# A change to a kernel

A Trainium2 kernel in Tile. Each change is traced through the code before it is run; then its result is given, and at the end why.

## The reference

~~~python
import jax, jax.numpy as jnp
from jax import lax
import numpy as np
D_MODEL = 1024
BATCH = 1
SEQ = 512
DEPTH = 1
GRID_W = 64
EPS = 1e-6
NEG_INF = -1e30
NA_HEADS = 8
NA_HEAD_DIM = 64
NA_WIN_H = 8
NA_WIN_W = 16
NA_QBLOCK_W = 16
NA_BAND_W = NA_QBLOCK_W + NA_WIN_W
NA_WIDTH = NA_HEADS * NA_HEAD_DIM
MLA_HEADS = 8
MLA_QK_NOPE = 64
MLA_QK_ROPE = 32
MLA_V_DIM = 64
MLA_Q_LORA = 256
MLA_KV_LORA = 128
MLA_QBLOCK = 128
MLA_WIDTH = MLA_HEADS * MLA_V_DIM
ROPE_THETA = 10000.0
MIX_WIDTH = NA_WIDTH + MLA_WIDTH
D_IN = 3 * NA_WIDTH + MLA_Q_LORA + MLA_KV_LORA + MLA_QK_ROPE
D_FF = 2816
kernel_name = "hybrid_na_mla_macaron_block"
def rms_norm(x, g):
    xf = x.astype(jnp.float32)
    y = xf * lax.rsqrt(jnp.mean(xf * xf, axis=-1, keepdims=True) + EPS)
    return (y * g.astype(jnp.float32)).astype(x.dtype)
def swiglu(h, w_gu, w_down):
    gate, up = jnp.split(h @ w_gu, 2, axis=-1)
    return (jax.nn.silu(gate) * up) @ w_down
def grid_rope_tables(seq):
    t = jnp.arange(seq)
    row = (t // GRID_W).astype(jnp.float32)
    col = (t % GRID_W).astype(jnp.float32)
    n_freq = MLA_QK_ROPE // 4
    inv_freq = 1.0 / (ROPE_THETA ** (jnp.arange(n_freq, dtype=jnp.float32) / n_freq))
    ang = jnp.concatenate([row[:, None] * inv_freq[None, :], col[:, None] * inv_freq[None, :]], axis=-1)
    return jnp.cos(ang), jnp.sin(ang)
def apply_rope(x, cos, sin):
    xf = x.astype(jnp.float32)
    x1, x2 = jnp.split(xf, 2, axis=-1)
    return jnp.concatenate([x1 * cos - x2 * sin, x2 * cos + x1 * sin], axis=-1).astype(x.dtype)
def neighbourhood_attention(q, k, v, rpb):
    B, S, H, D = q.shape
    R = S // GRID_W
    KH = min(NA_WIN_H, R)
    NCB = GRID_W // NA_QBLOCK_W
    rows = jnp.arange(R)
    row_start = jnp.clip(rows - KH // 2, 0, R - KH)
    key_rows = row_start[:, None] + jnp.arange(KH)
    c0 = jnp.arange(NCB) * NA_QBLOCK_W
    band_start = jnp.clip(c0 - NA_WIN_W // 2, 0, GRID_W - NA_BAND_W)
    key_cols = band_start[:, None] + jnp.arange(NA_BAND_W)
    q_cols = c0[:, None] + jnp.arange(NA_QBLOCK_W)
    win_start = jnp.clip(q_cols - NA_WIN_W // 2, 0, GRID_W - NA_WIN_W)
    kc = key_cols[:, None, :]
    col_mask = (kc >= win_start[..., None]) & (kc < win_start[..., None] + NA_WIN_W)
    row_off = key_rows - rows[:, None] + (NA_WIN_H - 1)
    col_off = jnp.clip(kc - q_cols[:, :, None] + (NA_WIN_W - 1), 0, 2 * NA_WIN_W - 2)
    bias = rpb.astype(jnp.float32)[:, row_off[:, None, None, :, None], col_off[None, :, :, None, :]]
    bias = bias.transpose(1, 2, 0, 3, 4, 5)
    bias = jnp.where(col_mask[:, None, :, None, :], bias, NEG_INF)
    qg = q.reshape(B, R, NCB, NA_QBLOCK_W, H, D)
    ridx = key_rows[:, None, :, None]
    cidx = key_cols[None, :, None, :]
    kg = k.reshape(B, R, GRID_W, H, D)[:, ridx, cidx]
    vg = v.reshape(B, R, GRID_W, H, D)[:, ridx, cidx]
    s = jnp.einsum('brnqhd,brnijhd->brnhqij', qg, kg).astype(jnp.float32) * (D ** -0.5)
    s = s + bias[None]
    sh = s.shape
    p = jax.nn.softmax(s.reshape(sh[:-2] + (sh[-2] * sh[-1],)), axis=-1).reshape(sh)
    o = jnp.einsum('brnhqij,brnijhd->brnqhd', p.astype(v.dtype), vg)
    return o.reshape(B, S, H * D)
def latent_attention(c_q, c_kv, k_rope, q_norm_g, w_uq, kv_norm_g, w_ukv, cos, sin):
    B, S, _ = c_q.shape
    H = MLA_HEADS
    q = (rms_norm(c_q, q_norm_g) @ w_uq).reshape(B, S, H, MLA_QK_NOPE + MLA_QK_ROPE)
    q_nope, q_rot = jnp.split(q, [MLA_QK_NOPE], axis=-1)
    kv = (rms_norm(c_kv, kv_norm_g) @ w_ukv).reshape(B, S, H, MLA_QK_NOPE + MLA_V_DIM)
    k_nope, v = jnp.split(kv, [MLA_QK_NOPE], axis=-1)
    q_rot = apply_rope(q_rot, cos[:, None, :], sin[:, None, :])
    k_rot = apply_rope(k_rope, cos, sin)
    scale = (MLA_QK_NOPE + MLA_QK_ROPE) ** -0.5
    nqb = S // MLA_QBLOCK
    def block(args):
        qn, qr = args
        s = (jnp.einsum('bqhd,bkhd->bhqk', qn, k_nope)
             + jnp.einsum('bqhd,bkd->bhqk', qr, k_rot)).astype(jnp.float32) * scale
        p = jax.nn.softmax(s, axis=-1)
        return jnp.einsum('bhqk,bkhd->bqhd', p.astype(v.dtype), v)
    qn_b = q_nope.reshape(B, nqb, MLA_QBLOCK, H, MLA_QK_NOPE).swapaxes(0, 1)
    qr_b = q_rot.reshape(B, nqb, MLA_QBLOCK, H, MLA_QK_ROPE).swapaxes(0, 1)
    o = lax.map(block, (qn_b, qr_b))
    return o.swapaxes(0, 1).reshape(B, S, H * MLA_V_DIM)
def setup_inputs(seed: int = 0) -> dict:
    key = jax.random.key(seed)
    ks = iter(jax.random.split(key, 32))
    def w(shape, fan_in):
        return jax.random.normal(next(ks), shape, jnp.float32) * (fan_in ** -0.5)
    def gain(n):
        return 1.0 + 0.05 * jax.random.normal(next(ks), (DEPTH, n), jnp.float32)
    L = DEPTH
    return {
        "x": jax.random.normal(next(ks), (BATCH, SEQ, D_MODEL), jnp.float32),
        "ffn1_pre_g": gain(D_MODEL),
        "ffn1_w_gu": w((L, D_MODEL, 2 * D_FF), D_MODEL),
        "ffn1_w_down": w((L, D_FF, D_MODEL), D_FF),
        "ffn1_post_g": gain(D_MODEL),
        "mix_pre_g": gain(D_MODEL),
        "w_in": w((L, D_MODEL, D_IN), D_MODEL),
        "na_rpb": 0.1 * jax.random.normal(next(ks), (L, NA_HEADS, 2 * NA_WIN_H - 1, 2 * NA_WIN_W - 1), jnp.float32),
        "mla_q_norm_g": gain(MLA_Q_LORA),
        "mla_w_uq": w((L, MLA_Q_LORA, MLA_HEADS * (MLA_QK_NOPE + MLA_QK_ROPE)), MLA_Q_LORA),
        "mla_kv_norm_g": gain(MLA_KV_LORA),
        "mla_w_ukv": w((L, MLA_KV_LORA, MLA_HEADS * (MLA_QK_NOPE + MLA_V_DIM)), MLA_KV_LORA),
        "na_out_norm_g": gain(NA_WIDTH),
        "mla_out_norm_g": gain(MLA_WIDTH),
        "w_out": w((L, MIX_WIDTH, D_MODEL), MIX_WIDTH),
        "mix_post_g": gain(D_MODEL),
        "ffn2_pre_g": gain(D_MODEL),
        "ffn2_w_gu": w((L, D_MODEL, 2 * D_FF), D_MODEL),
        "ffn2_w_down": w((L, D_FF, D_MODEL), D_FF),
        "ffn2_post_g": gain(D_MODEL),
    }
def reference(x, ffn1_pre_g, ffn1_w_gu, ffn1_w_down, ffn1_post_g, mix_pre_g, w_in, na_rpb,
              mla_q_norm_g, mla_w_uq, mla_kv_norm_g, mla_w_ukv, na_out_norm_g, mla_out_norm_g,
              w_out, mix_post_g, ffn2_pre_g, ffn2_w_gu, ffn2_w_down, ffn2_post_g):
    B, S, _ = x.shape
    cos, sin = grid_rope_tables(S)
    split_at = [NA_WIDTH, 2 * NA_WIDTH, 3 * NA_WIDTH,
                3 * NA_WIDTH + MLA_Q_LORA, 3 * NA_WIDTH + MLA_Q_LORA + MLA_KV_LORA]
    h = x
    for l in range(DEPTH):
        f = swiglu(rms_norm(h, ffn1_pre_g[l]), ffn1_w_gu[l], ffn1_w_down[l])
        h = h + 0.5 * rms_norm(f, ffn1_post_g[l])
        z = rms_norm(h, mix_pre_g[l]) @ w_in[l]
        q_na, k_na, v_na, c_q, c_kv, k_rope = jnp.split(z, split_at, axis=-1)
        hs = (B, S, NA_HEADS, NA_HEAD_DIM)
        o_na = neighbourhood_attention(q_na.reshape(hs), k_na.reshape(hs), v_na.reshape(hs), na_rpb[l])
        o_mla = latent_attention(c_q, c_kv, k_rope, mla_q_norm_g[l], mla_w_uq[l],
                                 mla_kv_norm_g[l], mla_w_ukv[l], cos, sin)
        mixed = jnp.concatenate([rms_norm(o_na, na_out_norm_g[l]),
                                 rms_norm(o_mla, mla_out_norm_g[l])], axis=-1) @ w_out[l]
        h = h + rms_norm(mixed, mix_post_g[l])
        f = swiglu(rms_norm(h, ffn2_pre_g[l]), ffn2_w_gu[l], ffn2_w_down[l])
        h = h + 0.5 * rms_norm(f, ffn2_post_g[l])
    return h
_drawn_inputs = setup_inputs
def setup_inputs(seed=0):
    import zlib
    import numpy as np
    out = dict(_drawn_inputs(seed))
    spreads = {}
    factors = {'ffn2_post_g': 3.595}
    for name, (base, spread) in spreads.items():
        noise = np.random.default_rng([zlib.crc32(name.encode()), seed]).standard_normal(out[name].shape)
        drawn = base * np.exp(spread * noise) if base else spread * noise
        out[name] = __import__('jax').numpy.asarray(drawn.astype(out[name].dtype))
    for name, factor in factors.items():
        out[name] = (out[name] * factor).astype(out[name].dtype)
    return out
~~~

## The kernel

This version passes the check below. Parts that the changes do not touch are left out, as marked.

~~~python
import math
from bisect import bisect_left, bisect_right
from contextlib import ExitStack
from heapq import heapify, heappop, heappush
import numpy as np
import concourse.bass as bass
import concourse.tile as tile
from concourse import mybir
from concourse._compat import with_exitstack
F32 = mybir.dt.float32
F32R = mybir.dt.float32r
AF = mybir.ActivationFunctionType
ALU = mybir.AluOpType
AX = mybir.AxisListType
P = 128
D = 1024
S = 512
NT = S // P
KD = D // P
FF = 2816
NFC = FF // P
GW = 64
GR = 8
EPS = 1e-6
NH = 8
TAIL = 4
class Ring:
    def __init__(self, items):
        self.items = items
        self.i = 0
    def get(self):
        r = self.items[self.i % len(self.items)]
        self.i += 1
        return r
class Plan:
    ahead, margin = 250, 0
    TAIL = {"ACT": 95, "DVE": 75, "POOL": 45, "PE": 176}
    LAG = {"ACT": 60, "DVE": 50, "POOL": 85, "PE": 120, "SP": 60}
    def __init__(self, tc):
        self.tc, self.ops, self.maps = tc, [], {}
        nc = tc.nc
        self.engines = {"ACT": nc.scalar, "DVE": nc.vector, "POOL": nc.gpsimd, "PE": nc.tensor, "SP": nc.sync}
    def engine(self, name):
        plan = self
        class Engine:
            def __getattr__(self, op):
                return lambda *a, **k: plan.add(name, op, a, k)
        return Engine()
    @staticmethod
    def runs(x):
        name, ap = x.tensor.name, [list(d) for d in x.ap]
        kind = name.rsplit("_", 1)[0]
        if kind in ("h1", "h2", "gd0", "gd1"):
            n = math.prod(c for _, c in ap)
            return [((kind, 0), [(x.offset, x.offset + n)])]
        if kind not in ("m32", "memr", "psum"):
            return []
        pitch, parts = ap[0]
        p0, o = divmod(x.offset, pitch)
        runs = [(o, o + 1)]
        for step, c in sorted(ap[1:], key=lambda d: abs(d[0])):
            if step == 0 or c == 1:
                continue
            lo, hi = runs[0][0], runs[-1][1]
# ... lines 65 to 69 left out
        if kind == "psum":
            return [((kind, 0), sorted({(a // 512 * 512, (b + 511) // 512 * 512) for a, b in runs}))]
        halves = [i for i in range(2) if p0 < 64 * i + 64 and p0 + parts > 64 * i]
        return [((kind, i), runs) for i in halves]
    def touch(self, n, key, lo, hi, write, deps):
        starts, pieces = self.maps.setdefault(key, ([0], [(None, ())]))
        for x in (lo, hi):
            i = bisect_right(starts, x) - 1
# ... lines 78 to 80 left out
        for i in range(bisect_left(starts, lo), bisect_left(starts, hi)):
            w, readers = pieces[i]
            if w is not None and w != n:
                deps.add(w)
            if write:
                deps.update(r for r in readers if r != n)
                pieces[i] = (n, ())
            elif not readers or readers[-1] != n:
                pieces[i] = (w, readers + (n,))
    def add(self, eng, op, a, k):
        is_ap = lambda x: hasattr(x, "ap") and hasattr(x, "offset")
        outs = [x for x in (*a[:1], k.get("out"), k.get("accum_out")) if x is not None and is_ap(x)]
        ins = [x for x in (*a[1:], *(v for n, v in k.items() if n not in ("out", "accum_out"))) if is_ap(x)]
        n, deps = len(self.ops), set()
        for x in ins:
            for key, runs in self.runs(x):
                for lo, hi in runs:
                    self.touch(n, key, lo, hi, key[0] == "psum", deps)
        for x in outs:
            for key, runs in self.runs(x):
                for lo, hi in runs:
                    self.touch(n, key, lo, hi, True, deps)
        cols = max(math.prod(c for _, c in list(x.ap)[1:]) for x in outs[:1] + ins)
        kind = lambda x: x.tensor.name.rsplit("_", 1)[0]
        size = math.prod(c for _, c in list(outs[0].ap))
        big = [x for x in ins if math.prod(c for _, c in list(x.ap)[1:]) > 1]
        in_sb = sum(kind(x) != "psum" for x in big)
        tail, lock, dma = self.TAIL.get(eng, 0), False, 0
        if op == "dma_start":
            run = min(list(x.ap)[-1][1] for x in (outs[0], ins[0]))
            dma = 4 * size / (380 if run >= 1024 else 320 if run >= 512 else 230 if run >= 256 else 180 if run >= 128 else 60)
            busy, tail = (330 if eng == "SP" else 400 if eng == "ACT" else 1000), 0
        elif eng == "PE":
            busy = max(109, (cols + 32) / 2.4) * (1 + (op == "matmul" and a[1].dtype == F32))
            tail += cols / 2.4 - busy
        else:
            fix, per = {"ACT": (190, 0.834) if in_sb else (132, 0.872), "DVE": (140, 1.045), "POOL": (90, 1.0)}[eng]
            if ALU.pow in a:
                fix, per = 390, 160
            elif eng == "POOL" and in_sb > 1:
                fix, per = (130, 2.2) if cols > 256 else (300, 1.2)
            fix += 90 * (AF.Exp in a) + 45 * (op == "scalar_tensor_tensor")
            if k.get("accum_out") is not None:
                fix += 195 if eng == "ACT" else 75
            busy = fix + per * cols - tail
            in_psum = sum(kind(x) == "psum" for x in big + outs)
            lock = in_sb > 1 or in_sb and (eng == "POOL" or not in_psum and eng == "DVE")
        self.ops.append((eng, op, a, k, deps, busy, tail, lock, dma))
    def place(self, prio, back):
        ops, n = self.ops, len(self.ops)
        left, after = self.left[back][:], self.after[back]
        free = dict.fromkeys(self.engines, 0.0)
        ready = {e: [] for e in free}
        soon = {e: [] for e in free}
        est, start = [0.0] * n, [0.0] * n
        lock = dma = idle = warm = 0.0
        landed = [0.0] * 7
        for i in range(n):
            if not left[i]:
                heappush(soon[ops[i][0]], (0.0, prio[i], i))
        done = 0
        while done < n:
            t, e = min((max(free[e], 0.0 if ready[e] else soon[e][0][0]), e) for e in free if ready[e] or soon[e])
            while soon[e] and soon[e][0][0] <= t:
                s, p, i = heappop(soon[e])
                heappush(ready[e], (p, i))
            p, i = ready[e][0]
            if e != "PE" and e != "SP" and soon[e]:
                c = min(((q, s, j) for s, q, j in soon[e] if s < t + max(min(ops[i][5], self.ahead), 0 if e != "POOL" else ops[i][5]/2)), default=(p, 0, i))
                if c[0] < p - self.margin:
                    p, i = c[0], c[2]
# ... lines 152 to 157 left out
            if lk:
                s = max(s, lock)
                lock = s + busy
            if e == "PE" and not back:
                if s > idle + 1900:
                    warm = s + 3400
# ... lines 164 to 168 left out
            if xfer:
                if back:
                    x = max(s + 500, dma)
                    dma = x + xfer
                    end = dma + 1300 + 330
                    free[e] = max(free[e], dma - 4000)
                else:
                    x = s + busy + 1300
                    end = max(x, dma) + xfer + 500
                    dma = end - 500
                    if e != "SP":
                        end = min(end, x + 2 * xfer + 500)
# ... lines 181 to 195 left out
    def issue(self, rounds=6):
# ... lines 197 to 202 left out
        self.after = f, b
# ... lines 204 to 211 left out
        for i in sorted(range(n), key=lambda i: (best[1][i], i)):
            eng, op, a, k = self.ops[i][:4]
            r = getattr(self.engines[eng], op)(*a, **k)
            self.tc.keep_in_program_order(r)
def r_(ap):
    return ap.bitcast(F32R)
@with_exitstack
def hybrid_block(ctx, tc, A, out):
    nc = tc.nc
    plan = Plan(tc)
    ACT, DVE, POOL, PE, SP = (plan.engine(e) for e in ("ACT", "DVE", "POOL", "PE", "SP"))
    NCOL, N32 = 53184, 14144
    sb = ctx.enter_context(tc.tile_pool(name="sb", bufs=1))
    pp = ctx.enter_context(tc.tile_pool(name="pp", bufs=1, space=bass.MemoryType.PSUM))
    dp = ctx.enter_context(tc.tile_pool(name="dp", bufs=1, space=bass.MemoryType.DRAM))
    m32 = sb.tile([P, N32], F32, name="m32")
    mem = sb.tile([P, NCOL - N32], F32R, name="memr").bitcast(F32)
    at = [0, 0]
    psum = pp.tile([P, 8 * 512], F32, name="psum")
    h1 = dp.tile([S, D], F32, name="h1")
    h2 = dp.tile([S, D], F32, name="h2")
    gd = [dp.tile([NFC * P, S], F32, name=f"gd{i}") for i in range(2)]
    def bank(i, n=512):
        return psum[:, i * 512 : i * 512 + n]
    def new(n):
        at[0] += n
        assert at[0] <= N32
        return m32[:, at[0] - n : at[0]]
    def newr(n):
        at[1] += n
        assert at[1] <= NCOL - N32
        return mem[:, at[1] - n : at[1]]
# ... lines 244 to 255 left out
    gbuf, scr = big[:, :2048], big[:, 2048:]
    def cut(n, k, o=0):
        return Ring([scr[:, o + i * n : o + (i + 1) * n] for i in range(k)])
    tmps = cut(1024, 3)
    sqr = scr[:, 2688:3200]
    bst = Ring([new(8) for _ in range(8)])
# ... lines 262 to 267 left out
    R0 = at[1]
    def reg(o, n):
        assert R0 + o + n <= NCOL - N32
        return mem[:, R0 + o : R0 + o + n]
    xb = [0, 4096]
    def xt(k, t0, t1):
        out = []
        for a in range(2):
            o = a * 2048 + k * 256
            if t1 <= 256 or t0 >= 256:
                out.append(reg(xb[t0 // 256] + o + t0 % 256, t1 - t0))
            else:
                v = reg(xb[0] + o, 256)
                out.append(bass.AP(tensor=v.tensor, offset=v.offset, ap=[v.ap[0], [xb[1] - xb[0], 2], [1, 256]]))
        return out
# ... lines 283 to 285 left out
    def load_g(name, n=1024):
        t = gbs.get()
        v = A[name]
        SP.dma_start(t[:, :n], bass.AP(tensor=v.tensor, offset=v.offset, ap=[[0, P], [1, n]]))
        return t
    def split(dst_hi, dst_lo, src, eng=DVE):
        ACT.copy(r_(dst_hi), src)
        eng.tensor_tensor(r_(dst_lo), src, dst_hi, ALU.subtract)
    def fetch(src, n=1024):
        raw = raws.get()[:, :n]
        SP.dma_start(raw, src)
        return raw
    def load_w(src, n=1024, eng=DVE, raw=None, to=None):
        raw = fetch(src, n) if raw is None else raw
        hi, lo = to or (his.get()[:, :n], los.get()[:, :n])
        split(hi, lo, raw, eng)
        return hi, lo
    def mm(ps, a, b, start, stop):
        return PE.matmul(ps, r_(a), r_(b), start=start, stop=stop, skip_group_check=True)
    def mm3(ps, a, b, start, stop):
        mm(ps, a[0], b[0], start, False)
        mm(ps, a[0], b[1], False, False)
        mm(ps, a[1], b[0], False, stop)
    def rstd(ms, st=stat):
        r = st.get()[:, 0:1]
        POOL.tensor_tensor(r, ms, nhalf, ALU.pow)
        return r
    def row_rms(src, scratch, scale, eps, st=stat):
        s = st.get()
        ACT.activation(scratch, src, AF.Square, scale=scale, accum_out=s[:, 0:1])
        DVE.tensor_scalar(s[:, 1:2], s[:, 0:1], eps, None, ALU.add)
        return rstd(s[:, 1:2], st)
    def norm(n, g, t=None, sq=None, st=stat):
        t = tmps.get() if t is None else t
        r = row_rms(h[n], t if sq is None else sq, 1.0 / 32, EPS, st)
        DVE.scalar_tensor_tensor(t, h[n], r, g, ALU.mult, ALU.mult)
        return t
    def put_xT(n, t, banks, raw=None):
        for hf in range(2):
            b = bank(banks[hf])
            for k in range(4):
                kk = hf * 4 + k
                PE.transpose(b[:, k * P : (k + 1) * P], t[:, kk * P : (kk + 1) * P], ident)
            bv = b.rearrange("p (k t) -> p k t", k=4)
            d = [
                reg(xb[n // 2] + a * 2048 + hf * 1024, 1024).rearrange("p (k t) -> p k t", k=4)[
                    :, :, (n % 2) * P : (n % 2 + 1) * P
                ]
                for a in range(2)
            ]
            split(d[0], d[1], bv)
            if raw is not None:
                ACT.copy(raw[:, hf * 512 : hf * 512 + 512], b)
    def ffn(w_gu, w_dn, gpost, on_tile, L, first, resid, mid_tile=None, rs=None):
        direct, steps = L["direct"], L["steps"]
        gdr = gd[0 if rs is not None else 1].rearrange("(c p) t -> c p t", p=P)
        ws = {}
        def load_gu(c):
            for u in range(2):
                i = 2 * c + u
                hi, lo = load_w(w_gu[i])
                ws[c, u] = (hi.rearrange("p (k j) -> p k j", k=KD), lo.rearrange("p (k j) -> p k j", k=KD))
        def gate_up(cs, spans, nxt):
            pb = {(c, u): bank((4 + 2 * c + u) % 8) for c in cs for u in range(2)}
            for i, (t0, t1) in enumerate(spans):
                for c in cs:
                    order = [(k, u) for u in range(2) for k in range(KD)]
                    for k, u in sorted(order) if c in by_k else order:
                        wh, wl = ws[c, u]
                        mm3(pb[c, u][:, t0:t1], (wh[:, k, :], wl[:, k, :]), xt(k, t0, t1),
                            k == 0 and i == 0, k == KD - 1 and i == len(spans) - 1)
            nxt()
            for c in cs:
                tm = L["tmp"].get()
                sil, g = tm[:, :512], tm[:, 512:]
                if rs is None:
                    ACT.activation(sil, pb[c, 0], AF.Silu)
                else:
                    DVE.tensor_tensor(sil, pb[c, 0], rs, ALU.mult)
                    ACT.activation(sil, sil, AF.Silu)
                    DVE.tensor_tensor(sil, sil, rs, ALU.mult)
                DVE.tensor_tensor(g, pb[c, 1], sil, ALU.mult)
                SP.dma_start(gdr[c], g)
        sums, sets = L["sums"], L["sets"]
        raw4 = []
        outs = [scr[:, 512 * i : 512 * i + 512] for i in range(6)]
        gates, ups = Ring(outs[2:4]), Ring(outs[4:6])
        A_ = {}
        def operands(c):
            m = sets[0 if c == direct else (NFC - 1 - c) % 3]
            sm = sums[L["order"](c)]
            if not raw4:
                o = raws.i % 3
                raw4.append(Ring([raws.items[o], tts[0], raws.items[(o + 1) % 3], raws.items[(o + 2) % 3]]))
            S1, S2, S3, S4 = (sm[:, 512 * i : 512 * i + 512] for i in range(4))
            rg, ru = raw4[0].get(), raw4[0].get()
            SP.dma_start(rg, w_gu[2 * c])
            SP.dma_start(ru, w_gu[2 * c + 1])
            a11, a12, a21, a22 = rg[:, :512], rg[:, 512:], ru[:, :512], ru[:, 512:]
            hi = lambda i, j: m[:, 512 * i : 512 * j]
            lo = lambda i, j: m[:, 3584 + 512 * i : 3584 + 512 * j]
            eng = DVE if c < direct + 2 else POOL
            eng.tensor_tensor(S1, a21, a22, ALU.add)
            split(hi(0, 2), lo(0, 2), rg)
            eng.tensor_tensor(S2, S1, a11, ALU.subtract)
            eng.tensor_tensor(S3, a11, a21, ALU.subtract)
            split(hi(2, 3), lo(2, 3), a22)
            split(hi(3, 5), lo(3, 5), sm[:, 512:1536])
            eng.tensor_tensor(S4, a12, S2, ALU.subtract)
            split(hi(5, 6), lo(5, 6), S1)
            split(hi(6, 7), lo(6, 7), S4)
            A_[c] = [(hi(i, i + 1), lo(i, i + 1)) for i in range(7)]
        def winograd(c):
            b0 = (4 * c) % 8
            al, be, ga, de = (bank(b0 + i) for i in range(4))
            l, r = slice(0, 256), slice(256, 512)
            B = L["B"]
            def prod(ps, i, b):
                ah, al_ = A_[c][i]
                bh, bl = (v.rearrange("p (k t) -> p k t", k=4) for v in B[b])
                for k in range(4):
                    ks = slice(k * P, k * P + P)
                    mm3(ps, (ah[:, ks], al_[:, ks]), (bh[:, k, :], bl[:, k, :]), k == 0, k == 3)
            prod(al[:, l], 0, "11")
            prod(be[:, r], 3, "T2")
            prod(be[:, l], 1, "21")
            prod(ga[:, l], 4, "T3")
            prod(ga[:, r], 5, "T1")
            prod(de[:, l], 2, "T4")
            prod(de[:, r], 6, "22")
            if c + 1 < NFC:
                operands(c + 1)
            p1, u2, u34 = outs[0][:, l], outs[0][:, r], outs[1]
            G, U = gates.get(), ups.get()
            two = lambda x: x.rearrange("p (a t) -> p a t", a=2)
            twice = lambda x: bass.AP(tensor=x.tensor, offset=x.offset, ap=[x.ap[0], [0, 2], [1, 256]])
            pair = lambda x, y: bass.AP(tensor=x.tensor, offset=x.offset, ap=[x.ap[0], [y.offset - x.offset, 2], [1, 256]])
            ACT.copy(p1, al[:, l])
            DVE.tensor_tensor(pair(G[:, l], u2), two(be), twice(p1), ALU.add)
            DVE.tensor_tensor(two(u34), two(ga), twice(u2), ALU.add)
            ACT.activation(G[:, l], G[:, l], AF.Silu)
            DVE.tensor_tensor(ga[:, r], ga[:, r], u34[:, l], ALU.add)
            DVE.tensor_tensor(de, de, u34, ALU.add)
            ACT.activation(G[:, r], de[:, r], AF.Silu)
            swap = lambda x: bass.AP(tensor=x.tensor, offset=x.offset + 256, ap=[x.ap[0], [-256, 2], [1, 256]])
            up = psum[:, (b0 + 2) * 512 + 256 : (b0 + 3) * 512 + 256]
            DVE.tensor_tensor(swap(U), two(up), swap(G), ALU.mult)
            SP.dma_start(gdr[c], U)
        def after(c):
            if 0 < c < direct - 1:
                load_gu(c + 1)
            for f in steps.get(c, ()):
                f()
            if c == direct - 1:
                operands(direct)
        by_k = ()
        if rs is None:
            load_gu(0)
            load_gu(1)
            gate_up((0, 1), [(t, t + 256) for t in first], lambda: after(1))
        else:
            ws, by_k = first, (0, 1)
            gate_up((0,), [(0, S)], lambda: after(0))
            gate_up((1,), [(0, S)], lambda: after(1))
        for c in range(2, direct):
            gate_up((c,), [(0, S)], lambda: after(c))
        for c in range(direct, NFC):
            winograd(c)
        slots, last_w = ([reg(o, 1024) for o in x] for x in (L["slots"], L["last_w"]))
        gT = {}
        def load_gT(c):
            raw = half_g.get()
            SP.dma_start(raw, gdr[c])
            m = slots[c]
            gT[c] = (m[:, :512], m[:, 512:])
            split(m[:, :512], m[:, 512:], raw)
        half_g = Ring([gbuf[:, 1024:1536], gbuf[:, 1536:], tts[0][:, :512], tts[0][:, 512:]])
        def down(c, n, w, first, last, hfs=(0, 1)):
            t = slice(n * P, (n + 1) * P)
            for (a, b) in ((0, 0), (0, 1), (1, 0)):
                for hf in hfs:
                    mm(bank(2 * n + hf), gT[c][a][:, t], w[b][:, hf * 512 : hf * 512 + 512],
                       first and a + b == 0, last and a == 1)
        g = load_g(gpost)
        w01 = []
        for c in range(2):
            w01.append(load_w(w_dn[c * P : (c + 1) * P, :]))
            load_gT(c)
        for ns in ((0, 1), (2, 3)):
# ... lines 475 to 479 left out
        for c in range(2, NFC - TAIL):
            w = load_w(w_dn[c * P : (c + 1) * P, :])
            load_gT(c)
            for n in range(NT):
                down(c, n, w, c == 0, False)
        ws = []
        for c in range(NFC - TAIL, NFC):
            ws.append(load_w(w_dn[c * P : (c + 1) * P, :], to=last_w if c == NFC - 1 else None))
            load_gT(c)
        ts, sqs = cut(1024, 2), cut(512, 2, 2048)
        for n in range(NT):
            s = stat.get()
            t = ts.get()
            for hf in range(2):
                c = slice(hf * 512, hf * 512 + 512)
                for i, k in enumerate(range(NFC - TAIL, NFC)):
                    down(k, n, ws[i], False, i == TAIL - 1, (hf,))
                if hf == 0 and mid_tile:
                    mid_tile(n)
                f = bank(2 * n + hf)
                ACT.activation(sqs.get(), f, AF.Square, scale=1.0 / 16, accum_out=s[:, hf : hf + 1])
                if hf:
                    DVE.tensor_scalar(s[:, 2:3], s[:, 0:1], s[:, 1:2], 4 * EPS, ALU.add, ALU.add)
                DVE.tensor_tensor(t[:, c], f, g[:, c], ALU.mult)
            r = rstd(s[:, 2:3])
# ... lines 505 to 508 left out
    def wino_steps(x, B, like):
        at = {"11": (0, 0), "21": (1, 0), "22": (1, 1), "T1": (0, 0), "T2": (1, 1), "T3": (0, 1), "T4": (1, 0)}
        def put(name):
            return lambda: split(like(B[name][0]), like(B[name][1]), x(*at[name]))
        def less(eng, a, b, out):
            return lambda: eng.tensor_tensor(x(*out), x(*a), x(*b), ALU.subtract)
        sums = {
            "T1": less(DVE, (0, 1), (0, 0), (0, 0)), "T3": less(DVE, (1, 1), (0, 1), (0, 1)),
            "T2": less(DVE, (1, 1), (0, 0), (1, 1)), "T4": less(DVE, (1, 0), (1, 1), (1, 0)),
        }
        return put, sums
    def tok_rows(v, n):
        return bass.AP(tensor=v.tensor, offset=v.offset + n * 16 * D, ap=[[D, 16], [GW * D, GR], [1, D]])
    def load_bias(i):
        v = A["rpb"]
        for c in range(16):
            src = bass.AP(tensor=v.tensor, offset=v.offset + i * 15 * 256 + 8 + c, ap=[[256, GR], [64, 32], [1, 32]])
            SP.dma_start(tts[i][GR * c : GR * c + GR, :], src)
    xall = big[:, 1024:5120].rearrange("p (k t) -> p k t", k=KD)
    xraw = [xall[:, k, :] for k in range(KD)]
    rs, one, gcol = gbuf[:, :512], tts[0][:, :P], tts[0][:, P : P + KD]
# ... lines 530 to 537 left out
    def two(c, x, k0, k1):
        v, w = x[2 * c], x[2 * c + 1]
        return bass.AP(tensor=v.tensor, offset=v.offset + k0 * P,
                       ap=[v.ap[0], [w.offset - v.offset, 2], [1, (k1 - k0) * P]])
    def load_wx(c, k0, k1, eng=SP):
        eng.dma_start(two(c, wraw, k0, k1), A["ffn1_w_gu"][2 * c : 2 * c + 2].rearrange("u p c -> p u c")[:, :, k0 * P : k1 * P])
    def split_wx(c, k0, k1, eng=ACT):
        hi, lo, src = (two(c, x, k0, k1) for x in (his.items, los.items, wraw))
        if eng is ACT:
            ACT.copy(r_(hi), src)
        else:
            DVE.tensor_copy(r_(hi), src)
        DVE.tensor_tensor(r_(lo), src, hi, ALU.subtract)
    def load_xT(k0, k1):
        SP.dma_start(xall[:, k0:k1, :], A["xT"][k0:k1].rearrange("k p t -> p k t"))
    def split_xT(k):
        hi, lo = (
            bass.AP(tensor=v.tensor, offset=v.offset, ap=[v.ap[0], [xb[1] - xb[0], 2], [1, 256]])
            for v in (reg(xb[0] + a * 2048 + k * 256, 256) for a in range(2))
        )
        src = xraw[k].rearrange("p (a t) -> p a t", a=2)
        ACT.activation(r_(hi), src, AF.Copy, scale=gcol[:, k : k + 1])
        DVE.scalar_tensor_tensor(r_(lo), src, gcol[:, k : k + 1], hi, ALU.mult, ALU.subtract)
# ... lines 561 to 588 left out
    for n in range(NT):
        r = row_rms(h[n], psum[:, :1024], 1.0 / 32, EPS)
        dg = gbuf[:, 512 + n * P : 512 + (n + 1) * P]
        DVE.tensor_scalar_mul(dg, ident, r)
        PE.matmul(bank(3)[:, n * P : (n + 1) * P], one, dg, start=n == 0, stop=n == NT - 1, skip_group_check=True)
    ACT.copy(rs, bank(3))
    gm, mixt = [], {}
    wv = []
    def load_wv():
        gm.append(load_g("mix_pre_g"))
        for u in range(4):
            o = 18432 + 2048 * u
            wv.append(load_w(A["w_v"][u], to=(reg(o, 1024), reg(o + 1024, 1024))))
    def mix_xT(n):
        put_xT(n, mixt[n], (2 * n, 2 * n + 1))
    def mid1(n):
        if n == 0:
            load_wv()
            load_bias(0)
        if n > 1:
            mix_xT(n - 2)
    def after1(n, t):
        mixt[n] = t
        SP.dma_start(h1[n * P : (n + 1) * P, :], h[n])
        mixt[n] = norm(n, gm[0], mixt[n], psum[:, 2 * n * 512 : (2 * n + 2) * 512])
    def pairs(spots):
        return {k: (reg(a, 1024), reg(b, 1024)) for k, (a, b) in spots.items()}
    his_los = mem[:, :7168]
    B1 = pairs({k: (8192 + 2048 * i, 9216 + 2048 * i) for i, k in enumerate(("11", "21", "22", "T1", "T2", "T3", "T4"))})
    def scale(k):
        return lambda: DVE.scalar_tensor_tensor(xraw[k], xraw[k], gcol[:, k : k + 1], rs, ALU.mult, ALU.mult)
    put, sums = wino_steps(lambda i, j: xall[:, 4 * i : 4 * i + 4, 256 * j : 256 * j + 256], B1,
                           lambda v: v.rearrange("p (k t) -> p k t", k=4))
    steps1 = {
        2: [scale(k) for k in range(8)] + [put("11")],
        3: [sums["T1"], put("21"), put("22"), sums["T3"]],
        4: [sums["T2"], put("T1"), put("T3"), sums["T4"]], 5: [put("T2"), put("T4")],
    }
    L1 = {
        "tmp": Ring([h[0], h[1]]), "sums": (hall[:, :2048], hall[:, 2048:]),
        "sets": (reg(22528, 7168), reg(0, 7168), his_los), "B": B1, "steps": steps1, "direct": 6,
        "order": lambda c: 1 if c < 8 else (c + 1) % 2,
        "slots": [1024 * i for i in range(7)] + [8192 + 1024 * i for i in range(6)]
        + [26624 + 1024 * i for i in range(4)] + [7168] + [14336 + 1024 * i for i in range(4)],
        "last_w": (26624, 27648),
    }
    ffn(A["ffn1_w_gu"], A["ffn1_w_down"], "ffn1_post_g", after1, L1, ws1, lambda n: tok_rows(A["x"], n), mid1, rs)
    scb, trb, pob, prb = Ring((0, 1)), Ring((2, 3)), Ring((4, 5)), Ring((6, 7))
    def nb():
        return prb.get()
    V = reg(8192, 4096).rearrange("p (n c) -> p n c", n=NT)
    def put_v(V, n, ps):
        v = V[:, n, :]
        f = lambda o, s: bass.AP(tensor=v.tensor, offset=v.offset + o, ap=[v.ap[0], [256, 4], [s, 2], [1, 64]])
        split(f(0, 192), f(64, 64), ps.rearrange("p (j e d) -> p j e d", j=4, e=2))
    half = cut(256, 6)
    tts.append(scr[:, 1536:2560])
    for n in range(NT):
        ps = bank(2 * n)
# ... lines 648 to 656 left out
    def qk_pair(j):
        m = reg(15360 + 3200 * (j % 2), 3200)
        t4 = [m[:, 1152 + i * 512 : 1664 + i * 512] for i in range(4)]
        qk[j] = [(m[:, 0:576], t4[0], t4[1]), (m[:, 576:1152], t4[2], t4[3])]
        for u in range(2):
            wh, wl = (a.rearrange("p (k c) -> p k c", k=KD) for a in load_w(A["w_qk"][2 * j + u]))
            ps = bank(nb())
            for k in range(KD):
                mm3(ps, (wh[:, k, :], wl[:, k, :]), xt(k, 0, S), k == 0, k == KD - 1)
            for e in range(2):
                q, kh, kl = qk[j][e]
                src = ps[e * 64 : e * 64 + 64, :]
                a, b = e * 64, 64 - e * 64
                if u == 0:
                    ACT.activation(r_(q[a : a + 64, :S]), src, AF.Copy, scale=-0.125)
                    DVE.scalar_tensor_tensor(r_(q[b : b + 64, :S]), src, -0.125, q[a : a + 64, :S], ALU.mult, ALU.subtract)
                    DVE.tensor_copy(r_(q[:, S:]), q[:, 0:64])
                else:
                    ACT.copy(r_(kh[a : a + 64]), src)
                    DVE.tensor_tensor(r_(kl[a : a + 64]), src, kh[a : a + 64], ALU.subtract)
                    ACT.copy(r_(kh[b : b + 64]), src)
                    POOL.tensor_copy(r_(kl[b : b + 64]), kl[a : a + 64])
    oT = {}
    oA = reg(26624, 4096)
    Q_AT = (7168, 5120, 18432, 19456, 20480, 12288, 13312, 25600)
    W_AT = ((4096, 4608, 6144, 6656), (7168, 7680, 21504, 22016), (18432, 18944, 22528, 23040), (23552, 24064, 15872, 17920))
    sqs = [h[0][:, 512:], tts[0][:, :512]]
    def put_o(j, ps, c0=0):
        m = oA[:, j * 1024 : (j + 1) * 1024] if j < 4 else reg(Q_AT[2 * j - 7], 1024)
        oT[j] = (m[:, :512], m[:, 512:])
        g, w = j // 4, ps.shape[-1]
        hi, lo = m[:, c0 : c0 + w], m[:, 512 + c0 : 512 + c0 + w]
        ACT.activation(r_(hi), ps, AF.Copy, scale=gout[:, j : j + 1])
        DVE.scalar_tensor_tensor(r_(lo), ps, gout[:, j : j + 1], hi, ALU.mult, ALU.subtract)
        acc = sqs[g][:, c0 : c0 + w]
        def square(o):
            if g:
                POOL.tensor_tensor(o, ps, ps, ALU.mult)
            else:
                ACT.activation(o, ps, AF.Square)
        if j % 4 == 0:
            square(acc)
            return
        sq = sqr[:, c0 : c0 + w]
        square(sq)
        if j % 4 < 3:
            POOL.tensor_tensor(acc, acc, sq, ALU.add)
    def o_rstd(g, ns):
        b = bank(trb.get(), 8)
        w = 2 * len(ns)
        for i, v in enumerate((sqs[g], sqr)):
            for n, t in enumerate(ns):
                PE.matmul(b[:, 2 * n : 2 * n + 2], v[:, t * P : (t + 1) * P], ones, start=i + n == 0,
                          stop=i == 1, skip_group_check=True)
        s = stat.get()[:, :w]
        DVE.tensor_scalar(s, b[:, :w], 1.0 / 512, EPS, ALU.mult, ALU.add)
        r = ors[g][:, 2 * ns[0] : 2 * ns[0] + w]
        POOL.tensor_tensor(r, s, nhalf.to_broadcast([P, w]), ALU.pow)
        return ors[g][:, ::2]
    def by_column(l, k, o, outs):
        DVE.reciprocal(l[:, :k], l[:, :k])
        v = bass.AP(tensor=l.tensor, offset=l.offset, ap=[l.ap[0], [1, k], [0, 64]])
        POOL.tensor_copy(o.rearrange("p (k c) -> p k c", k=k), v)
        for n, out in enumerate(outs):
            PE.transpose(out, o[:, n * P : (n + 1) * P], ident)
    def na_bias(hd):
        tt = tts[hd // 4].rearrange("p (r j c) -> p r j c", r=GR, j=4)[:, :, hd % 4, :]
        tm = tmr.get()
        rev = tt[:, ::-1, ::-1].rearrange("p r c -> p c r")
        f = lambda x: x.rearrange("p (c r) -> p c r", r=GR)
        z = zero.to_broadcast([P, 16, GR])
        POOL.tensor_tensor(f(tm[:, :256]), f(mask), rev, ALU.subtract)
        for p, o in ((slice(0, 64), 0), (slice(64, P), 16)):
            POOL.tensor_tensor(f(tm[p, 256:]), z[p], rev[p, o : o + 16, :], ALU.subtract)
        return tm
    tmr = Ring([gbuf[:, 384 * i : 384 * i + 384] for i in range(3)])
    tms = {}
    def na_pair(j):
# ... lines 735 to 738 left out
        for e in range(2):
# ... lines 740 to 747 left out
            for n in range(NT):
# ... lines 749 to 767 left out
                L = sc.shape[-1]
# ... lines 769 to 812 left out
        SP.dma_start(t, bass.AP(tensor=v.tensor, offset=v.offset + o, ap=[[0, P], [1, t.shape[-1]]]))
# ... lines 814 to 862 left out
    Q = {}
    wq = {}
    def q_weights(u):
        raw = raws.get()
        to, src = raw.rearrange("p (i c) -> p i c", i=8), A["w_uq"][u].rearrange("p (i c) -> p i c", i=8)
        for o, c0, c1 in ((0, 0, 96), (96, 80, 96), (112, 64, 80)):
            SP.dma_start(to[:, :, o : o + c1 - c0], src[:, :, c0:c1])
        wq[u] = [x.rearrange("p (k h c) -> p k h c", k=2, h=4) for x in load_w(None, raw=raw)]
    def q_head(hd):
        hi, lo = wq[hd // 4]
        i = hd % 4
        ps = bank(prep.get())
        for k in range(2):
            mm3(ps, (hi[:, k, i, :], lo[:, k, i, :]), (cTh[k], cTl[k]), k == 0, k == 1)
        q = reg(Q_AT[hd], 1024)
        Q[hd] = (q[:, :512], q[:, 512:])
        DVE.tensor_tensor(ps, ps, tbl, ALU.mult)
        split(q[:, :512], q[:, 512:], ps)
# ... lines 881 to 889 left out
    def rope_rows(hd):
        k = cT[64:128, :, 3, :]
        d = kbuf[hd][0][64:128, :]
        step = kbuf[hd][1].offset - kbuf[hd][0].offset
        o = r_(bass.AP(tensor=d.tensor, offset=d.offset, ap=[d.ap[0], [step, 2], [1, 512]]))
        POOL.dma_start(o, r_(k))
    def k_pair(j):
        ps = bank(prep.get())
        w = [a[:, j * P : (j + 1) * P] for a in wk]
        mm3(ps, w, (cTh[2], cTl[2]), True, True)
        for e in range(2):
            hd = 2 * j + e
            kh, kl = kbuf[hd]
            split(kh[0:64], kl[0:64], ps[e * 64 : e * 64 + 64, :])
    def mla_pair(j, hf):
        po = bank(pob.get())
        c0 = hf * 256
        o = osr.get()
        l = stat.get()
        for e in range(2):
            hd = 2 * j + e
            kt = kbuf[hd]
            qh, ql = Q[hd]
            pt = pts.get()
            ph, pl = (pt[:, a * 1024 : (a + 1) * 1024].rearrange("p (m t) -> p m t", m=NT) for a in range(2))
            for n in (2 * hf, 2 * hf + 1):
                t = slice(n * P, (n + 1) * P)
                ps = bank(scb.get())
                mm3(ps, (qh[:, t], ql[:, t]), kt, True, True)
                s = stat.get()
                DVE.tensor_reduce(s[:, 0:1], ps, AX.X, ALU.min)
                sc = half.get()
                i = 2 * (n % 2) + e
                ACT.activation(sc, ps, AF.Exp, bias=s[:, 0:1], scale=-1.0, accum_out=l[:, i : i + 1])
                bt = bank(trb.get())
                for m in range(NT):
                    PE.transpose(bt[:, m * P : (m + 1) * P], sc[:, m * P : (m + 1) * P], ident)
                t = slice(n % 2 * P, (n % 2 + 1) * P)
                split(ph[:, :, t], pl[:, :, t], bt.rearrange("p (m t) -> p m t", m=NT))
            pe = po[:, e * 256 : (e + 1) * 256]
            for m in range(NT):
                v = V2[:, m, hd * P : (hd + 1) * P]
                mm(pe, v, ph[:, m, :], e == 0 and m == 0, False)
                mm(pe, v, pl[:, m, :], False, m == NT - 1)
            a, b = e * 64, 64 - e * 64
            ACT.copy(o[a : a + 64], pe[b : b + 64])
            DVE.tensor_tensor(o[a : a + 64], pe[a : a + 64], o[a : a + 64], ALU.add)
        r = rowb.get()
        by_column(l, 4, tts[0][:, 512:768], [r[:, :P], r[:, P:]])
        DVE.tensor_tensor(o, r, o, ALU.mult)
        put_o(4 + j, o, c0)
    scb, trb, pob, prb = Ring((0, 1)), Ring((2, 3)), Ring((4,)), Ring((5, 6))
    rowb = Ring([bank(7)[:, :256], bank(7)[:, 256:]])
    pts = Ring([reg(8192, 2048), reg(10240, 2048)])
    half, osr = cut(512, 4), cut(256, 2, 2048)
    def w_out_a(n, hf):
        t, c = slice(n * P, (n + 1) * P), slice(hf * 512, hf * 512 + 512)
        ps = bank(nb())
        for j in range(4):
            oh, ol = oT[j]
            mm3(ps, (oh[:, t], ol[:, t]), (wa[j][0][:, c], wa[j][1][:, c]), j == 0, j == 3)
        ACT.activation(h[n][:, c], ps, AF.Copy, scale=rA[:, n : n + 1])
    def w_b(j):
        to = [reg(o, 512) for o in W_AT[j]]
        step = [b - a for a, b in zip(W_AT[j][::2], W_AT[j][1::2])]
        raw = fetch(A["w_out"][4 + j]).rearrange("p (a c) -> p a c", a=2)
        hi, lo = (bass.AP(tensor=x.tensor, offset=x.offset, ap=[x.ap[0], [d, 2], [1, 512]])
                  for x, d in zip(to[::2], step))
        split(hi, lo, raw, POOL)
        return to[:2], to[2:]
    def w_out_b(n, b0, hr):
        t = slice(n * P, (n + 1) * P)
        mx = h[n]
        SP.dma_start(hr, h1[n * P : (n + 1) * P, :])
        ps = psum[:, b0 * 512 : b0 * 512 + 1024]
        for j in range(4):
            oh, ol = oT[4 + j]
            for hf in range(2):
                c = slice(hf * 512, hf * 512 + 512)
                mm3(ps[:, c], (oh[:, t], ol[:, t]), (wb[j][0][hf], wb[j][1][hf]), j == 0, j == 3)
        DVE.scalar_tensor_tensor(mx, ps, rB[:, n : n + 1], mx, ALU.mult, ALU.add)
        sq = reg(Q_AT[6] + 256, 1)
        sq = r_(bass.AP(tensor=sq.tensor, offset=sq.offset, ap=[sq.ap[0], [Q_AT[4] - Q_AT[6], 2], [512, 2], [1, 256]]))
        r = row_rms(mx.rearrange("p (a b c) -> p a b c", a=2, b=2), sq, 1.0 / 32, EPS, bst)
        DVE.tensor_tensor(mx, mx, gp, ALU.mult)
        DVE.scalar_tensor_tensor(mx, mx, r, hr, ALU.mult, ALU.add)
        SP.dma_start(h2[n * P : (n + 1) * P, :], mx)
        r = row_rms(mx.rearrange("p (a b c) -> p a b c", a=2, b=2), sq, 1.0 / 32, EPS, bst)
        DVE.scalar_tensor_tensor(hr, mx, r, gn, ALU.mult, ALU.mult)
        put_xT(n, hr, (2, 3), mx)
    for hd in range(1, NH - 1):
        rope_rows(hd)
    for j in range(4):
        k_pair(j)
    rope_rows(NH - 1)
    wa = [load_w(A["w_out"][j], eng=POOL) for j in range(4)]
    gp, gn = load_g("mix_post_g"), load_g("ffn2_pre_g")
    wb = [w_b(0)]
    parts = [(n, hf) for n in (2, 3, 0, 1) for hf in range(2)]
    for i, (j, hf) in enumerate(((0, 1), (0, 0), (1, 1), (1, 0), (2, 1), (3, 1))):
        mla_pair(j, hf)
        for _ in range((2, 1, 1, 1, 2, 1)[i]):
            w_out_a(*parts.pop(0))
        if i == 1:
            wb.append(w_b(1))
        if i == 3:
            wb += [w_b(2), w_b(3)]
    rB = o_rstd(1, (2, 3))
    xb[1] = 26624
    mla_pair(2, 0)
    w_out_b(2, 5, raws.get())
    mla_pair(3, 0)
    w_out_b(3, 5, raws.get())
    o_rstd(1, (0, 1))
    w_out_b(0, 5, tmps.get())
    w_out_b(1, 0, tmps.get())
    def after2(n, t):
        for hf in range(2):
            c = slice(hf * 512, hf * 512 + 512)
            SP.dma_start(tok_rows(out, n)[:, :, c], h[n][:, c])
    B2 = pairs({"11": (xb[0], xb[0] + 2048), "21": (xb[0] + 1024, xb[0] + 3072), "22": (xb[1] + 1024, xb[1] + 3072)}
               | {k: (4096 + 2048 * i, 5120 + 2048 * i) for i, k in enumerate(("T1", "T2", "T3", "T4"))})
    h4 = hall.rearrange("p (n k t) -> p n k t", n=NT, k=KD)
    put, sums = wino_steps(lambda i, j: h4[:, 2 * j : 2 * j + 2, 4 * i : 4 * i + 4, :], B2,
                           lambda v: v.rearrange("p (k n t) -> p n k t", k=4, n=2))
    steps2 = {1: [sums["T1"], sums["T3"], sums["T2"], put("T1"), sums["T4"]], 2: [put("T2"), put("T3"), put("T4")]}
    L2 = {
        "tmp": cut(1024, 3), "sums": (hall[:, :2048], gbuf),
        "sets": (reg(12288, 7168), reg(19456, 7168), his_los), "B": B2, "steps": steps2, "direct": 3,
        "order": lambda c: c % 2,
        "slots": [19456 + 1024 * i for i in range(7)] + [4096 + 1024 * i for i in range(15)],
        "last_w": (19456, 20480),
    }
    ffn(A["ffn2_w_gu"], A["ffn2_w_down"], "ffn2_post_g", after2, L2, (256, 0), lambda n: h2[n * P : (n + 1) * P, :])
    plan.issue()
def _tables():
    c = np.arange(S) // GR
    r = np.arange(S) % GR
    inv = (1.0 / (np.float32(10000.0) ** (np.arange(8, dtype=np.float32) / np.float32(8)))).astype(np.float32)
    ang = np.concatenate([r[:, None].astype(np.float32) * inv, c[:, None].astype(np.float32) * inv], -1)
    cos = np.cos(ang.astype(np.float64))
    sin = np.sin(ang.astype(np.float64))
    scale = -(96.0 ** -0.5)
    tbl = np.empty((P, S), np.float64)
    tbl[:64] = scale
# ... lines 1035 to 1039 left out
    kc = np.arange(32)
    bad = (kc[None] < ci[:, None]) | (kc[None] >= ci[:, None] + 16)
    m = np.repeat(np.where(bad, 1e30, 0.0), GR, axis=1)
    f = lambda a: np.ascontiguousarray(a, dtype=np.float32)
    return {"ident": f(np.eye(P)), "tbl": f(tbl), "tokt": f(tok.reshape(P, NT * 64)), "mask": f(m)}
def _layout(inputs):
    a = {k: np.asarray(v) for k, v in inputs.items()}
    x = a["x"].reshape(GR, GW, KD, P)
    d = {"x": a["x"].reshape(S, D), "xT": x.transpose(2, 3, 1, 0).reshape(KD, P, S)}
# ... lines 1049 to 1068 left out
    d.update(_tables())
    return {k: np.ascontiguousarray(v) for k, v in d.items()}
def kernel(**inputs):
    import concourse.bacc as bacc
# ... lines 1073 to 1075 left out
    for name, a in _layout(inputs).items():
        arrays["in_" + name] = a
        aps[name] = nc.dram_tensor("in_" + name, a.shape, mybir.dt.from_np(a.dtype), kind="ExternalInput").ap()
    out = nc.dram_tensor("out_0", (S, D), F32, kind="ExternalOutput").ap()
# ... lines 1080 to 1084 left out
~~~

## The check

Each version is built for the chip and then run in the instruction-level simulator with its race detector on. The run must end, and the outputs must be finite and agree with the reference within bounds. A version can fail by a data race, a semaphore race, a deadlock, NaN or inf, wrong values, a read of memory that it has not written, or a refusal by the build. The simulator fills memory that was never written with NaN and refuses most reads of bytes that still belong to an earlier tile. Tile gives a tile its slot at its first write; tiles of one tag take their slots in the order in which the code first writes them, while other ready work may be reordered; a deadlock over slots is found when the kernel is built.

## Change 1, to the kernel above

~~~diff
--- before.py
+++ after.py
@@ -108,7 +108,7 @@
         tail, lock, dma = self.TAIL.get(eng, 0), False, 0
         if op == "dma_start":
             run = min(list(x.ap)[-1][1] for x in (outs[0], ins[0]))
-            dma = 4 * size / (380 if run >= 1024 else 320 if run >= 512 else 230 if run >= 256 else 180 if run >= 128 else 60)
+            dma = 4 * size / (300 if run >= 1024 else 280 if run >= 512 else 230 if run >= 256 else 180 if run >= 128 else 60)
             busy, tail = (330 if eng == "SP" else 400 if eng == "ACT" else 1000), 0
         elif eng == "PE":
             busy = max(109, (cols + 32) / 2.4) * (1 + (op == "matmul" and a[1].dtype == F32))
@@ -119,7 +119,7 @@
                 fix, per = 390, 160
             elif eng == "POOL" and in_sb > 1:
                 fix, per = (130, 2.2) if cols > 256 else (300, 1.2)
-            fix += 90 * (AF.Exp in a) + 45 * (op == "scalar_tensor_tensor")
+            fix += 90 * (AF.Exp in a) + 1280 * (cols == 1 and (AF.Exp in a or AF.Silu in a)) + 45 * (op == "scalar_tensor_tensor")
             if k.get("accum_out") is not None:
                 fix += 195 if eng == "ACT" else 75
             busy = fix + per * cols - tail
@@ -343,7 +343,7 @@
         def load_gu(c):
             for u in range(2):
                 i = 2 * c + u
-                hi, lo = load_w(w_gu[i])
+                hi, lo = load_w(w_gu[i], **L["own"].get(i, {}))
                 ws[c, u] = (hi.rearrange("p (k j) -> p k j", k=KD), lo.rearrange("p (k j) -> p k j", k=KD))
         def gate_up(cs, spans, nxt):
             pb = {(c, u): bank((4 + 2 * c + u) % 8) for c in cs for u in range(2)}
@@ -432,7 +432,7 @@
             DVE.tensor_tensor(swap(U), two(up), swap(G), ALU.mult)
             SP.dma_start(gdr[c], U)
         def after(c):
-            if 0 < c < direct - 1:
+            if rs is not None and 0 < c < direct - 1:
                 load_gu(c + 1)
             for f in steps.get(c, ()):
                 f()
@@ -440,17 +440,19 @@
                 operands(direct)
         by_k = ()
         if rs is None:
-            load_gu(0)
-            load_gu(1)
-            gate_up((0, 1), [(t, t + 256) for t in first], lambda: after(1))
+            for c in range(direct):
+                load_gu(c)
+            gate_up(range(direct), [(t, t + 256) for t in first], lambda: [after(c) for c in range(1, direct)])
         else:
             ws, by_k = first, (0, 1)
             gate_up((0,), [(0, S)], lambda: after(0))
             gate_up((1,), [(0, S)], lambda: after(1))
-        for c in range(2, direct):
-            gate_up((c,), [(0, S)], lambda: after(c))
+            for c in range(2, direct):
+                gate_up((c,), [(0, S)], lambda: after(c))
         for c in range(direct, NFC):
             winograd(c)
+        if rs is not None:
+            ACT.activation(scr[:, 0:1], ups.items[(ups.i - 1) % 2][:, 0:1], AF.Exp)
         slots, last_w = ([reg(o, 1024) for o in x] for x in (L["slots"], L["last_w"]))
         gT = {}
         def load_gT(c):
@@ -626,7 +628,7 @@
     }
     L1 = {
         "tmp": Ring([h[0], h[1]]), "sums": (hall[:, :2048], hall[:, 2048:]),
-        "sets": (reg(22528, 7168), reg(0, 7168), his_los), "B": B1, "steps": steps1, "direct": 6,
+        "sets": (reg(22528, 7168), reg(0, 7168), his_los), "B": B1, "steps": steps1, "direct": 6, "own": {},
         "order": lambda c: 1 if c < 8 else (c + 1) % 2,
         "slots": [1024 * i for i in range(7)] + [8192 + 1024 * i for i in range(6)]
         + [26624 + 1024 * i for i in range(4)] + [7168] + [14336 + 1024 * i for i in range(4)],
@@ -679,7 +681,7 @@
     oT = {}
     oA = reg(26624, 4096)
     Q_AT = (7168, 5120, 18432, 19456, 20480, 12288, 13312, 25600)
-    W_AT = ((4096, 4608, 6144, 6656), (7168, 7680, 21504, 22016), (18432, 18944, 22528, 23040), (23552, 24064, 15872, 17920))
+    W_AT = ((4096, 4608, 6144, 6656), (7168, 7680, 5120, 5632), (18432, 18944, 22528, 23040), (23552, 24064, 15872, 17920))
     sqs = [h[0][:, 512:], tts[0][:, :512]]
     def put_o(j, ps, c0=0):
         m = oA[:, j * 1024 : (j + 1) * 1024] if j < 4 else reg(Q_AT[2 * j - 7], 1024)
@@ -1000,6 +1002,7 @@
     w_out_b(2, 5, raws.get())
     mla_pair(3, 0)
     w_out_b(3, 5, raws.get())
+    ACT.activation(scr[:, 0:1], half.items[3][:, 0:1], AF.Silu)
     o_rstd(1, (0, 1))
     w_out_b(0, 5, tmps.get())
     w_out_b(1, 0, tmps.get())
@@ -1016,6 +1019,8 @@
     L2 = {
         "tmp": cut(1024, 3), "sums": (hall[:, :2048], gbuf),
         "sets": (reg(12288, 7168), reg(19456, 7168), his_los), "B": B2, "steps": steps2, "direct": 3,
+        "own": {4: {"to": (reg(19456, 1024), reg(21504, 1024)), "eng": POOL},
+                5: {"to": (reg(20480, 1024), reg(24576, 1024)), "eng": POOL}},
         "order": lambda c: c % 2,
         "slots": [19456 + 1024 * i for i in range(7)] + [4096 + 1024 * i for i in range(15)],
         "last_w": (19456, 20480),
~~~

### Trace

1. The hunks, in order.
 - Plan DMA rates 380/320 become 300/280: cost numbers only.
 - Plan gains 1280 for one-column `Exp`/`Silu`: cost only.
 - `load_gu` passes `**L["own"].get(i, {})`: the destination and engine of a weight split.
 - `after` loads `c + 1` only if `rs is not None`.
 - For `rs is None`, all `direct` = 3 chunks are loaded and multiplied in one `gate_up`; banks `(4 + 2c + u) % 8`.
 - A one-column `Exp` into `scr[:, 0:1]` follows the winograd loop of the first ffn.
 - `L1` gets `"own": {}`.
 - `W_AT[1]`: the lo pair moves from 21504, 22016 to 5120, 5632.
 - A one-column `Silu` into `scr[:, 0:1]` precedes `o_rstd(1, (0, 1))`.
 - `L2` gets `own` for i = 4, 5 at reg 19456/21504 and 20480/24576, split by POOL.

2. Cost hunks. `place` turns costs into priorities and start times, and `issue` emits ops sorted by those. Dependencies come from `touch`, which the costs do not enter. `cols == 1 and (...)` gives a bool, so the product is a number. For the new ops `big` is empty, `in_sb` is 0 and the ACT pair (132, 0.872) applies; 132 + 90 + 1280 + 0.87 - 95 is positive. Parts of `place` and `issue` are left out, but the printed part shows only timing changing here.

3. `gate_up(range(3), ...)` with `first` = (256, 0). Spans are (256, 512), then (0, 256). Banks: c = 0 gives 4, 5; c = 1 gives 6, 7; c = 2 gives 0, 1. Six distinct banks. Does the second span lose the first? `start` holds at k == 0, i == 0 only, on columns 256:512. Per the Trainium skill's page on PSUM, that clears bits over the whole 2 KiB bank; the first i == 1 matmul finds clear bits in columns 0:256, overwrites, and later ones add. Each bank sees a single `start` per pass, so all three chunks accumulate correctly. Banks 0, 1 were last used by `w_out_b(1, 0, ...)`, earlier in program order and recorded under key "psum".

4. Do six weights fit at once? `two(c, x, ...)` indexes `x[2 * c + 1]` for c up to 1, so `his` and `los` hold at least four each. i = 0..3 take four ring entries; i = 4, 5 take `own` and leave the rings alone, since `to or (...)` skips `get`. The `own` blocks are [19456, 20480), [21504, 22528), [20480, 21504), [24576, 25600): disjoint. The inputs of `xt` sit at 0..4096 and, with `xb[1] = 26624`, at 26624..30720: no overlap. `B2` T blocks span 4096..12288. `operands(3)` writes set 0, 12288..19456; `operands(4)` picks (21 - 4) % 3 = 2, `his_los`; `operands(5)` picks 1, 19456 up, but is traced inside `winograd(4)`, after the matmuls. Weights stay intact until read.

5. The old loop reached c = 2 separately; now `lambda: [after(c) for c in range(1, direct)]` runs steps 1, then 2 and `operands(3)`, after the matmuls. The `tmp` ring has 3 entries for three chunks. `sums["T1"]` and the rest work on `hall`, not on `xt`'s region. Nothing is lost, and for `rs is not None` the loop over 2..5 keeps its old body.

6. `Exp` after winograd in ffn1. The source is the last `ups` entry; `swap(U)` wrote both 256-column halves, column 0 included. `Silu(gate) * up` on normalised inputs is far below the fp32 exponent limit. The destination is `p1`'s first column, whose reader, `twice(p1)`, is earlier in program order. `ts = cut(1024, 2)` rewrites it later. Harmless.

7. `Silu` before `o_rstd`. `half.items[3]` is `scr[:, 1536:2048]`, written by repeated `half.get()` calls in `mla_pair`: two e by two n, four per call. The destination column belongs to `half.items[0]`, last read by the transposes in `mla_pair(3, 0)`, earlier. `tmps.get()` later writes whole tiles by DMA. `sqr` is `scr[:, 2688:3200]`, untouched. This one is sound.

8. `W_AT[1]` = (7168, 7680, 5120, 5632). In `w_b(1)`, `to[::2]` starts at 7168 and 5120 with steps 512 and 512. ACT writes hi on 7168..8192; POOL writes lo on 5120..6144. It is called at `if i == 1`, after `mla_pair(0, 1)` and `mla_pair(0, 0)`. Are both blocks free then? `Q_AT[0]` = 7168 and `Q_AT[1]` = 5120 hold q of heads 0 and 1, whose last use is pair 0: as q they are free.

9. Is anything else kept there? `put_o` has `m = oA[...] if j < 4 else reg(Q_AT[2 * j - 7], 1024)`. `mla_pair(j, hf)` ends with `put_o(4 + j, o, c0)`. For pair 0: j = 4, 2·4 - 7 = 1, `Q_AT[1]` = 5120. So `oT[4]` = hi on 5120..5632 and lo on 5632..6144. `mla_pair(0, 1)` fills columns 256..511 of each half, `mla_pair(0, 0)` fills 0..255. The other pairs: j = 5 → 19456, 6 → 12288, 7 → 25600. Pair 0's attention output therefore occupies exactly the block `w_b(1)` writes next.

10. When is `oT[4]` read? Only in `w_out_b`: `oh, ol = oT[4 + j]`, with j = 0, for n = 2, 3, 0, 1, all called after the pair loop. No printed call of `put_o(4, ...)` follows i == 1. Order in the trace: `put_o` writes, `w_b(1)` overwrites, `w_out_b` reads. `touch` records the write-after-write and read-after-write edges, so the accesses are ordered, and the order is the harmful one.

11. Effect. `oh` becomes the low-part residual of the first column half of `w_out[5]`, and `ol` that of the second half: finite, small numbers in place of heads 0 and 1. The j = 0 product adds almost nothing where 128 of the 1024 mixed channels belong, for all 512 tokens. `wb[1]` itself is right. `mixed` loses about an eighth of its energy and is then normalised, so `h` is clearly shifted, and ffn2, whose output gain is scaled by 3.595, carries the shift on. The bytes were written and finite, so neither an unwritten read nor NaN arises.

12. Other overlaps of the new place: `W_AT[0]` covers 4096..5120 and 6144..7168, adjacent and disjoint. The `own` block at 19456 covers `Q_AT[3]`, home of `oT[5]`, but its load is traced after the last `w_out_b`, so it waits for those reads.

13. Weighing. Steps 2 to 7 and 12 leave no race, cycle, illegal operand or unwritten read. Step 9 leaves a fault that is certain on every schedule, because program order itself destroys `oT[4]`. The forecast is that the version should build and run to the end with finite outputs that miss the reference.

Verdict before the run: it gives wrong values (chance of passing: 3 in 100).

### Result

The version gave wrong values.

~~~text
output 0 (1, 512, 1024): relative error 3.104e-01 (under 2e-2 is asked for); farthest at (0, 127, 90): 3.5887603759765625 for -0.5200672149658203
~~~

## Trying a fix

Step 9 found it: `W_AT[1]`'s 5120 and 5632 are `Q_AT[1]`, where `oT[4]` lives, hence relative error 3.104e-01 against 2e-2, as at (0, 127, 90). The lo pair needs space free until `w_out_b(1, ...)`; 21504 and 22016 served before, and the `own` load there comes later.

~~~diff
--- before.py
+++ after.py
@@ -682,5 +682,5 @@
     oA = reg(26624, 4096)
     Q_AT = (7168, 5120, 18432, 19456, 20480, 12288, 13312, 25600)
-    W_AT = ((4096, 4608, 6144, 6656), (7168, 7680, 5120, 5632), (18432, 18944, 22528, 23040), (23552, 24064, 15872, 17920))
+    W_AT = ((4096, 4608, 6144, 6656), (7168, 7680, 21504, 22016), (18432, 18944, 22528, 23040), (23552, 24064, 15872, 17920))
     sqs = [h[0][:, 512:], tts[0][:, :512]]
     def put_o(j, ps, c0=0):
~~~

The lo pair returns to the place that the passing kernel used, so `oT[4]` survives until `w_out_b`. The new risk is the `own` block of i = 4, whose lo also starts at 21504. It is traced after the last `w_out_b`, so `touch` keeps its write behind those reads. Total space is unchanged. What remains is a second fault in the wider `gate_up` that the wrong values hid, which is unlikely. Chance of passing: 93 in 100.

The patched version passed the check.

The run confirms that restoring the low pair to 21504, 22016 cures the fault, with the rest of the change kept; the patched version was not run on a chip. It gives up only the move: the low write of the i = 4 `own` block at 21504 waits for `w_out_b`'s reads of `wb[1]`. Its high block at 19456 waits for the reads of `oT[5]` in any case. No other printed place needs mending.

## Why change 1 failed

The deciding rule comes from the code: two values that are both still to be read may not share one address range. `touch` keeps the accesses in program order, so the later value replaces the earlier one, and Tile adds the waits between them, so no race is reported.

Before the change, the low part's own range, clear of every block that `put_o` fills, protected these lines. A chip would run the same overwrite and be wrong too (not run).

The trace in hindsight. The forecast was right, and by the real cause. Step 9 decided it, after step 8 had found the block free of q; step 10 fixed the order of write, overwrite and read. One slip is found: step 2 gives the sum with 90 for both new ops, but the printed cost adds the 90 only for `Exp`; for `Silu` the sum is smaller and still positive, so nothing follows from it. The recount agrees: set index 17 % 3 = 2 for `operands(4)` and 16 % 3 = 1 for `operands(5)`, and 128 lost channels of 1024.

The pass of the patched version, which differs from the failing one in the `W_AT` line alone, shows that the wrong values hid no second fault that this check finds. Step 6's claim about the size of the `Exp` argument was a guess on data, and step 2 rested partly on left-out lines of `place` and `issue`. Step 4's four entries in `his` and `los` also rested on lines left out, since neither the making of these rings nor a call of `two` with c = 1 is printed. The pass contradicts none of the three.

To carry over. When a hand-placed buffer moves to a region freed by one use, check every table that aliases that region, here `Q_AT` serving both q and `put_o`'s outputs, for a value still to be read.
